# A change to a kernel

A Trainium2 kernel in raw Bass. Each change is traced through the code before it is run; then its result is given, and at the end why.

## The inputs

From the reference program:

~~~python
D_MODEL = 1024
BATCH = 1
SEQ = 512
DEPTH = 2
N_MIXERS = 2
N_A_LAYERS = (DEPTH + 1) // 2
N_B_LAYERS = DEPTH // 2
EPS = 1e-6
HG_HEADS = 6
HG_KDIM = 128
HG_VDIM = 128
HG_CHUNK = 64
HG_F = HG_HEADS * HG_KDIM
HG_V = HG_HEADS * HG_VDIM
MLA_HEADS = 6
MLA_Q_LORA = 384
MLA_KV_LORA = 256
MLA_NOPE = 128
MLA_ROPE = 64
MLA_QK = MLA_NOPE + MLA_ROPE
MLA_VDIM = 128
ROPE_THETA = 10000.0
Q_BLOCK = 128
MEM_LEN = 256
MEM_HEADS = 4
MEM_HDIM = 64
MEM_W = MEM_HEADS * MEM_HDIM
MIX_W = 768
OUT_W = MIX_W + MEM_W
HG_IN_W = 2 * HG_F + 2 * HG_V + MEM_W
MLA_IN_W = MLA_Q_LORA + MLA_KV_LORA + MLA_ROPE + MEM_W
D_FF = 2816
CONV_W = 3
DEPTH_2 = 1
CTX_LEN = 256
GRID_W = 64
W_CONV = 512
W_FNO = 512
N_FGROUPS = 4
N_HEADS = 8
HEAD_DIM = 64
W_ATTN = N_HEADS * HEAD_DIM
WIN_H = 8
WIN_W = 16
Q_BLOCK_W = 16
K_BLOCK_W = 2 * WIN_W
N_BRANCH = 3
NEG_INF = -1e30
D_IN = 4 * W_CONV + 2 * W_FNO + 4 * W_ATTN + N_BRANCH * D_MODEL
KV_LO = 4 * W_CONV + 2 * W_FNO + W_ATTN
def setup_inputs(seed=0):
    out = dict(first_inputs(seed))
    for name, value in second_inputs(seed + 1).items():
        if name != "x":
            out[name + "_2"] = value
    return out
def setup_inputs(seed=0):
    import zlib
    import numpy as np
    out = dict(_drawn_inputs(seed))
    spreads = {}
    factors = {'mix_norm_g': 3.416,
     'ffn_norm_g': 2.847,
     'mem_norm_g': 8.0,
     'mem_q_norm_g': 8.0,
     'mem_k_norm_g': 8.0,
     'conv_b': 2.941,
     'hg_lb_logits': 2.729,
     'hg_out_norm_g': 4.768,
     'mla_qa_norm_g': 8.0,
     'mla_kva_norm_g': 8.0,
     'mla_q_norm_g': 8.0,
     'mla_k_norm_g': 8.0,
     'ctx_2': 8.0,
     'c_ctx_2': 3.944,
     'norm_g_2': 5.454,
     'b_ada_2': 8.0,
     'b_in_2': 8.0,
     'b_conv_2': 64.0,
     'rpb_2': 200.0,
     'w_br_c_2': 2.769}
    for name, (base, spread) in spreads.items():
        noise = np.random.default_rng([zlib.crc32(name.encode()), seed]).standard_normal(out[name].shape)
        drawn = base * np.exp(spread * noise) if base else spread * noise
        out[name] = __import__('jax').numpy.asarray(drawn.astype(out[name].dtype))
    for name, factor in factors.items():
        out[name] = (out[name] * factor).astype(out[name].dtype)
    return out
~~~

## The kernel

This version passes the check below. Parts that the changes do not touch are left out, as marked.

~~~python
from contextlib import ExitStack
import numpy as np
import concourse.bass as bass
from concourse import mybir
from concourse.alu_op_type import AluOpType as ALU
F32, F32R, U32, I32 = mybir.dt.float32, mybir.dt.float32r, mybir.dt.uint32, mybir.dt.int32
ACT = mybir.ActivationFunctionType
AX = mybir.AxisListType.X
P, T, D, KC = 128, 512, 1024, 8
NMEM = 256
FF = 2816
FC = FF // P
HH = 6
# ... lines 14 to 70 left out
def build(nc, dr, out):
# ... lines 72 to 106 left out
    hq, hk, hb, hgate = (w(n, k, [P, HH, T]) for n, k in (("hq", 0), ("hk", 12), ("hb", 24), ("hgate", 36)))
    hv = w("hv", 48, [P, 4, HH * P])
    hA = w("hA", 60, [P, HH, T])
# ... lines 110 to 113 left out
    hS = w("hS", 24, [P, 3, HH, P])
# ... lines 115 to 120 left out
    mqn, mqr, mkn, mkr = (w("mqn", 16, [P, HH, T]), w("mqr", 28, [P, 3, T]), w("mkn", 34, [P, HH, T]),
# ... lines 122 to 124 left out
    mv = at("mv", HR, [P, 4, HH * P])
# ... lines 126 to 131 left out
    oh1, ol1 = w("oh1", 16, [P, HH, T], F32R), w("ol1", 34, [P, HH, T], F32R)
# ... lines 133 to 163 left out
    ps = nc.alloc_psum_tensor("ps", [P, 8, T], F32)
# ... lines 165 to 177 left out
    with ExitStack() as ctx:
# ... lines 179 to 191 left out
        yn_ready, hn_sq, hn_mm, hn_rstd, hn_done = (sem(n) for n in ("yn_ready", "hn_sq", "hn_mm", "hn_rstd", "hn_done"))
# ... lines 193 to 196 left out
        st_tr, st_ta, st_td, st_kv, st_s = (sem(n) for n in ("st_tr", "st_ta", "st_td", "st_kv", "st_s"))
# ... lines 198 to 304 left out
        def _(pe):
# ... lines 306 to 520 left out
                            t, u = slice(c * P, c * P + 64), slice(c * P + 64, c * P + P)
                            if k == 0:
                                last = mm(ps[:, h, c * P:(c + 1) * P], hk[:, h, c * P:(c + 1) * P], hq[:, h, c * P:(c + 1) * P],
                                          start=True, stop=True)
                            elif k < 7:
                                mm(ps[0:64, h, t], hk[:, h, t], hq[:, h, t], start=True, stop=True)
                                last = mm(ps[64:128, h, u], hk[:, h, u], hq[:, h, u], start=True, stop=True)
                            else:
                                last = mm(ps[0:64, h, u], hk[:, h, t], hq[:, h, u], start=True, stop=True)
                    last.then_inc(lv_mm, 1)
                s, b = S_Z0B + 3 + k // 2, k % 2
                if b == 0:
                    pe.wait_ge(emptied, s)
                    pe.wait_ge(lo_ready, s + 1)
                last = three(ps[:, 6 + b, :], wv(s % 2, 256, off=b * P), hv_(), 8)
                if b:
                    last.then_inc(used, 1)
            pe.wait_ge(lv_cp, 16)
            for j in range(2):
                hn_sums(H_QM0 + j, [whole("b64")])
            def key_transposes(n):
                pe.wait_ge(lv_k, 13 + n // 3)
                if n >= 2:
                    pe.wait_ge((st_ta, st_td)[n % 2], n // 2)
                for c in range(3):
                    last = nc.tensor.transpose(ps[:, n % 2, c * P:(c + 1) * P], hk[:, n, c * P:(c + 1) * P], cc("ident"))
                last.then_inc(st_tr, 1)
            def key_values(n):
                pe.wait_ge((st_ta, st_td)[n % 2], n // 2 + 1)
                if n >= 2:
                    pe.wait_ge(st_s, n - 1)
                else:
                    pe.wait_ge(emptied, S_O0)
                for c in range(3):
                    last = mm(ps[:, 6 + n % 2, c * P:(c + 1) * P], hkT[:, n, c, :], hv[:, c, n * P:(n + 1) * P],
                              start=True, stop=True)
                last.then_inc(st_kv, 1)
            def head_out(h):
                pe.wait_ge(st_s, h + 1)
                if h >= 2:
                    pe.wait_ge(ho_u, h - 1)
                    pe.wait_ge(ho_sq, h - 1)
                for c in range(4):
                    t = slice(c * P, (c + 1) * P)
                    last = mm(ps[:, 2 + h % 2, t], hv[:, c, h * P:(h + 1) * P], hA[:, h, t], start=True, stop=(c == 0))
                    if c:
                        last = mm(ps[:, 2 + h % 2, t], hS[:, c - 1, h, :], hq[:, h, t], start=False, stop=True)
                last.then_inc(ho_mm, 1)
            def head_sum(h):
                pe.wait_ge(ho_sq, h + 1)
                if h >= 2:
                    pe.wait_ge(y_lo, Y0_ORDER.index(h - 2) + 1)
                else:
                    pe.wait_ge(hn_done, H_QM0 + h + 1)
                mm(ps[:, 4 + h % 2, :], cc("ones"), sqbuf(h), start=True, stop=True).then_inc(ho_sum, 1)
            def mem_scores(n):
                t = slice(n % 4 * P, n % 4 * P + P)
                for e in range(2):
                    r = slice(64 * e, 64 * e + 64)
                    last = mm(ps[:, e, 0:NMEM], qm0[r, n // 4, t], km0[r, n // 4, :], start=True, stop=True)
                last.then_inc(e_sc, 1)
            def mem_transposes(n):
                if n == 0:
                    pe.wait_ge(st_s, HH)
                else:
                    pe.wait_ge(e_pt, n)
                for e in range(2):
                    pe.wait_ge(e_pn, 2 * n + e + 1)
                    for c in range(2):
                        last = nc.tensor.transpose(ps[:, 6, (2 * e + c) * P:(2 * e + c + 1) * P], prm0[n % 2][:, e, c * P:(c + 1) * P], cc("ident"))
                last.then_inc(e_tp, 1)
            def mem_values(n):
                t = slice(n % 4 * P, n % 4 * P + P)
                pe.wait_ge(e_pt, n + 1)
                if n == 4:
                    pe.wait_ge(y_lo, Y0_ORDER.index(6) + 1)
                for c in range(2):
                    for e in range(2):
                        h = 2 * (n // 4) + e
                        last = mm(ps[64 * e:64 * e + 64, 7, t], vm0[:, c, h * 64:(h + 1) * 64], ptm0[:, e, c, :],
# ... lines 601 to 611 stand in the diff
                if n < 5:
                    head_out(n + 1)
                if n < 6:
                    head_sum(n)
                else:
                    if n == 6:
                        pe.wait_ge(ho_u, 6)
                        pe.wait_ge(ho_sq, 6)
                        pe.wait_ge(lo_ready, S_O0 + 1)
                    out_part(S_O0, 2 * n - 12, 2 * n - 10, Y0_ORDER, y_lo, 0, y0_act)
                if n:
                    mem_transposes(n - 1)
                if n < 7:
                    pe.wait_ge(e_ex, 2 * n + 2)
                    mem_scores(n + 1)
                if n:
                    mem_values(n - 1)
            pe.wait_ge(e_ex, 16)
            out_rest(S_O0, Y0_ORDER, y_lo, 0, y0_act)
            def ffn(S_U, S_D, layer):
                slot_loop(S_U, 22, plain, raw=(2 * layer + 1, 2 * layer + 1, S_U - 1))
                pe.wait_ge(f_lo, 22 * layer + 11)
                with pe.Fori(0, 4) as i:
                    for n in range(2):
                        s = S_D + 2 * n
                        pe.wait_ge(emptied, 4 * i + (s - 2))
                        for hf in range(2):
                            pe.wait_ge(lo_ready, 4 * i + (s + hf + 1))
                            if n == 0 and hf == 1:
                                pe.wait_ge(f_lo, 22 * layer + 22)
                            par = (s + hf) % 2
                            for k in range(11):
                                for m, (a, b) in enumerate(((0, 0), (0, 1), (1, 0))):
                                    last = mm(ps[:, 4 + n, :], (whi, wlo)[a][:, par, k * P:(k + 1) * P],
                                              (gh, gl)[b][:, 11 * hf + k, :],
                                              start=(hf == 0 and k == 0 and m == 0), stop=(hf == 1 and k == 10 and m == 2))
                            last.then_inc(used, 1)
            ffn(S_U0, S_D0, 0)
            raw_slot(S_Z1, 2, 2, S_Z1 - 2)
            pe.wait_ge(emptied, S_Z1)
            pe.wait_ge(lo_ready, S_Z1 + 2)
            plain((S_Z1 + 1) % 2).then_inc(used, 1)
            for j in range(2):
                hn_sums(H_QM1 + j, [whole("b64")])
            pe.wait_ge(emptied, S_Z1 + 1)
            pe.wait_ge(lo_ready, S_Z1 + 3)
            plain(S_Z1 % 2).then_inc(used, 1)
            s = S_Z1 + 3
            pe.wait_ge(emptied, S_Z1 + 2)
            pe.wait_ge(lo_ready, s + 1)
            for b in range(2):
                last = three(ps[:, 2 * (s % 2) + b, :], wv(s % 2, 256, off=b * P), hv_(), 8)
                if b == 0:
                    hn_sums(H_C1, [whole("ones")] * 3)
            last.then_inc(used, 1)
            def job(pr, k):
                i = place(pr, k)
                bank = FB + i % 2
                s = S_UQ + 2 * pr
                if i < 2:
                    pe.wait_ge(emptied, S_Z1 + 3)
                else:
                    bp, bk = FLAT[i - 2]
                    if bk == 8:
                        pe.wait_ge(m_rs, bp + 1)
                    elif bk in (5, 6):
                        pe.wait_ge(v_ev, 2 * bp + bk - 4)
                    else:
                        pe.wait_ge(m_ev, taken(bp, bk))
                if k < 3:
                    if k == 0:
                        pe.wait_ge(lo_ready, s + 1)
                        pe.wait_ge(nl_lo, 3)
                    last = three(ps[:, bank, :], wv(s % 2, 384, off=k * P), lambda a, c: (lh, ll)[a][:, c, :], 3)
                    if k == 2:
                        last.then_inc(used, 1)
                elif k < 5:
                    if k == 3:
                        pe.wait_ge(lo_ready, s + 2)
                        pe.wait_ge(nl_lo, 5)
                    last = three(ps[:, bank, :], wv((s + 1) % 2, 512, off=(k - 3) * P), lambda a, c: (lh, ll)[a][:, 3 + c, :], 2)
                elif k < 7:
# ... lines 694 to 1035 left out
        def _(act):
# ... lines 1037 to 1092 left out
            act.wait_ge(k_in, 16)
            conv_upto(1)
            rnorm(0, ps[:, 7, :], rstdn[:], 1.0 / D, cc("e1"))
            conv_upto(2)
            for n in range(8):
                act.wait_ge(ev, 8 + n // 2 + 1)
                if n >= 2:
                    act.wait_ge(msq_added, n - 1)
                A(msq[:, n % 2, :], memT[:, n, :], ACT.Square).then_inc(msq_ready, 1)
            load_ada(3)
            load_ada(4)
            conv_upto(3)
            rnorm(1, ps[:, 4, 0:NMEM], msq[:, 2, :], 1.0 / D, cc("e1"))
            load_ada(5)
            load_ada(6)
            conv_upto(4)
            for a in range(7, 10):
                load_ada(a)
            conv_upto(5)
            load_ada(10)
            load_ada(11)
            for l in range(2):
                conv_upto(5 + l)
                for k in range(8):
                    hi(mh[l][:, k, :], wd=NMEM)
            conv_upto(7)
            def hn_sq_(r, tiles):
                for j, (wait, x) in enumerate(tiles):
                    i = HN_AT[r] + j
                    if wait:
                        wait()
                    if i >= 2:
                        act.wait_ge(hn_mm, i - 1)
                    A(sqbuf(i), x, ACT.Square).then_inc(hn_sq, 1)
            def hn_ln(r, scale, eps):
                act.wait_ge(hn_mm, HN_AT[r + 1])
                if r >= 2:
                    act.wait_ge(hn_done, r - 1)
                link(A(rst(r), ps[:, 4 + r % 2, :], ACT.Ln, bias=eps, scale=scale))
                A(rst(r), rst(r), ACT.Exp, scale=-0.5).then_inc(hn_rstd, 1)
            for l in range(2):
                conv_upto(S_M + 2 * l + 2)
                hn_sq_(H_KM + l, [(lambda: act.wait_ge(emptied, S_M + 2 * l + 1), (km0, km1)[l][:].rearrange("p a b -> p (a b)"))])
                conv_upto(S_M + 2 * l + 3)
            for l in range(2):
                hn_ln(H_KM + l, 1.0 / 64, cc("e1"))
            act.wait_ge(g_dve, 1)
            A(lbx[:, 0:18], lbx[:, 0:18], ACT.Exp).then_inc(g_act, 1)
            A(hk[:], hk[:], ACT.Sigmoid).then_inc(g_act, 1)
            A(hq[:], hq[:], ACT.Silu).then_inc(g_act, 1)
            for s in range(S_Z0B + 2, S_Z0B + 6):
                conv_upto(s)
            act.wait_ge(emptied, S_Z0B + 4)
            for j in range(2):
                hn_sq_(H_QM0 + j, [(None, qm0[:, j, :])])
            conv_upto(S_O0)
            act.wait_ge(emptied, S_Z0B + 6)
            A(hgate[:, 0:4, :], hgate[:, 0:4, :], ACT.Silu).then_inc(g_act, 1)
            def keys_by_token(n):
                act.wait_ge(st_tr, n + 1)
                A(hkT[:, n, 0:3, :], ps[:, n % 2, 0:3 * P].rearrange("p (c k) -> p c k", k=P), ACT.Copy).then_inc(st_ta, 1)
            def query_root(j):
                b = ps[:, 4 + j, :]
                act.wait_ge(hn_mm, HN_AT[H_QM0 + j + 1])
                link(A(b, b, ACT.Ln, bias=cc("e64"), scale=1.0))
                A(b, b, ACT.Exp, scale=-0.5).then_inc(hn_rstd, 1)
            def head_square(h):
                act.wait_ge(ho_mm, h + 1)
                if h >= 2:
                    act.wait_ge(ho_sum, h - 1)
                A(sqbuf(h), ps[:, 2 + h % 2, :], ACT.Square).then_inc(ho_sq, 1)
            def head_hi(h):
                act.wait_ge(y_t, h + 1)
                A(oh0[:, h, :], ps[:, 4 + h % 2, :], ACT.Copy).then_inc(y_hi, 1)
            def mem_hi(hp):
                act.wait_ge(e_pv, 4 * hp + 4)
                A(oh0[:, 6 + hp, :], ps[:, 7, :], ACT.Copy).then_inc(y_hi, 1)
            keys_by_token(0)
            act.wait_ge(emptied, S_O0)
            A(hgate[:, 4:6, :], hgate[:, 4:6, :], ACT.Silu).then_inc(g_act, 1)
# ... lines 1173 to 1180 stand in the diff
                    act.wait_ge(e_mx, n + 1)
                    if n >= 2:
                        act.wait_ge(e_tp, n - 1)
                    for e in range(2):
                        c = 2 * (n % 2) + e
                        A(prm0[n % 2][:, e, :], ps[:, e, 0:NMEM], ACT.Exp, bias=nmx[:, c:c + 1],
                          accum_out=sm[:, c:c + 1]).then_inc(e_ex, 1)
                if 1 <= n < 7:
                    head_hi(n - 1)
                if n == 5:
                    mem_hi(0)
                if n < 5:
                    head_square(n + 1)
                b = ps[:, 4 + n % 2, :]
                if n < 6:
# ... lines 1196 to 1202 stand in the diff
                conv_upto(S + 1)
                conv_upto(S + 2)
                for j in range(4):
                    conv_upto(S + j + 1)
                    for k in (2 * j, 2 * j + 1):
                        i = 8 * n + k
                        if k == 6:
                            act.wait_ge(half_taken, n // 2 + 1)
                        else:
                            act.wait_ge(emptied, S + j + 1)
                        if g:
                            hi_x(g, k)
                        act.wait_ge(sq_added, i - 1)
                        A(tb[k % 2], xT[:, k, :], ACT.Square).then_inc(sq_ready, 1)
                state["conv"] += S + 5 < NS
            out_proj(S_O0, 1, "ffn0")
            nc.scalar.preload_act_table_set("natural_log_exp_and_others")
            rnorm(2, ps[:, 7, :], rstdn[:], 1.0 / D, cc("e1"))
            def ffn_up(S, layer):
                cw, cb = VOFF[f"cw{layer}"], VOFF[f"cb{layer}"]
                b0 = 22 * layer
                conv_upto(S + 1)
                act.wait_ge(hi_ready, S + 2)
                with act.Fori(0, 11) as i:
                    for u in range(2):
                        s = S + u
                        par = s % 2
                        conv(s + 2, i)
                        act.wait_ge(f_lo, 2 * i + b0)
                        for ab in range(2):
                            act.wait_ge(f_sc, 4 * i + (2 * b0 + 2 * u + ab + 1))
                            col = cb + 22 * ab + u
                            wc = cw + 88 + 22 * ab + u
                            A(scr[:, 2 * u + ab, :], ps[:, 2 * par + ab, :], ACT.Identity, bias=vec[:, bass.ds(2 * i + col, 1)],
                              scale=vec[:, bass.ds(2 * i + wc, 1)]).then_inc(f_acc, 1)
                        act.wait_ge(f_conv, 2 * i + (b0 + u + 1))
                        A(scr[:, 2 * u, :], scr[:, 2 * u, :], ACT.Silu).then_inc(f_silu, 1)
                        act.wait_ge(f_g, 2 * i + (b0 + u + 1))
                        A(gh[:].rearrange("p c t -> p (c t)")[:, bass.ds((2 * i + u) * T, T)], scr[:, 2 * u, :],
                          ACT.Copy).then_inc(f_hi, 1)
                state["conv"] = S + 24
            def ffn_down(S, n, g=None):
                for k in range(8):
                    for j in (1, 2):
                        conv_upto(S + 2 * k + j)
                    act.wait_ge(emptied, S + 2 * k + 2)
                    if g:
                        hi_x(g, k)
                    i = 8 * n + k
                    act.wait_ge(sq_added, i - 1)
                    A(tb[k % 2], xT[:, k, :], ACT.Square).then_inc(sq_ready, 1)
                state["conv"] += 1
            ffn_up(S_U0, 0)
            ffn_down(S_D0, 2, "mix1")
            act.wait_ge(used, S_Z1)
            act.dma_start(posi[:], bass.AP(tensor=dr["pos"].tensor, offset=0, ap=[[0, P], [1, T]])).then_inc(pos_in, 16)
            nc.scalar.preload_act_table_set("natural_log_exp_and_others")
            rnorm(3, ps[:, 7, :], rstdn[:], 1.0 / D, cc("e1"))
            act.wait_ge(hi_ready, S_Z1 + 2)
            conv_upto(S_Z1 + 2)
            for j, dst in enumerate((sinT, cosT)):
                act.wait_ge(rp_d, j + 1)
                A(dst[:], posf[:, j, :], ACT.Sin).then_inc(rp_a, 1)
            nc.scalar.preload_act_table_set("natural_log_exp_and_others")
            def lat_hi(c):
                A(lh[:, c - 2, :], z1[:, c, :], ACT.Copy, scale=vv("qa", c - 2) if c < 5 else vv("kva", c - 5)).then_inc(nl_hi, 1)
            def hn_square(i, x):
                act.wait_ge(hn_mm, i - 1)
                A(sqbuf(i), x, ACT.Square).then_inc(hn_sq, 1)
            i0 = HN_AT[H_QM1]
            act.wait_ge(emptied, S_Z1 + 1)
            hn_square(i0, z1[:, 0, :])
            hn_square(i0 + 1, z1[:, 1, :])
            conv_upto(S_Z1 + 3)
            act.wait_ge(emptied, S_Z1 + 2)
            lat_hi(2)
            lat_hi(3)
            for j in range(2):
                hn_ln(H_QM1 + j, 1.0, cc("e64"))
            i0 = HN_AT[H_C1]
# ... lines 1283 to 1478 left out
        def _(dve):
# ... lines 1480 to 1599 left out
            l3 = vv("lb", 0, 18).rearrange("p (r h) -> p r h", h=HH)
            mxl, e3, sl = lbx[:, 18:24], lbx[:, 0:18].rearrange("p (r h) -> p r h", h=HH), lbt
            link(TT(mxl, l3[:, 0, :], l3[:, 1, :], ALU.max))
            link(TT(mxl, mxl, l3[:, 2, :], ALU.max))
            TT(e3, l3, mxl.unsqueeze(1).to_broadcast([P, 3, HH]), ALU.subtract).then_inc(g_dve, 1)
            take_z0(S_Z0B)
            dve.wait_ge(g_act, 1)
            link(TT(sl, e3[:, 0, :], e3[:, 1, :], ALU.add))
            link(TT(sl, sl, e3[:, 2, :], ALU.add))
            link(V.reciprocal(sl, sl))
            link(TT(lbt, e3[:, 0, :], sl, ALU.mult))
            link(TS(oml, lbt, -1.0, 1.0, ALU.mult, ALU.add))
            dve.wait_ge(g_act, 2)
            for h in range(HH):
                last = TS(hb[:, h, :], hk[:, h, :], oml[:, h:h + 1], lbt[:, h:h + 1], ALU.mult, ALU.add)
            last.then_inc(g_dve, 1)
            dve.wait_ge(g_dve, 2)
            TS(hk[:], hb[:], -1.0, 1.0, ALU.mult, ALU.add).then_inc(g_dve, 1)
            take_z0(S_Z0B + 1)
            take_z0(S_Z0B + 2)
            SC = float(P) ** -0.5
            dve.wait_ge(g_act, 3)
            for k in range(8):
                for hf in range(2):
                    dve.wait_ge(lv_mm, 2 * k + hf + 1)
                    if k == 0:
                        for h in range(3 * hf, 3 * hf + 3):
                            last = STT(out=hA[:, h, :].rearrange("p (c t) -> p c t", t=P), in0=ps[:, h, :].rearrange("p (c t) -> p c t", t=P),
                                       scalar=SC, in1=cc("ident").unsqueeze(1).to_broadcast([P, 4, P]), op0=ALU.mult, op1=ALU.mult)
                        last.then_inc(lv_cp, 1)
                        q = hq[:, 3 * hf:3 * hf + 3, :]
                        STT(out=q, in0=q, scalar=SC, in1=hb[:, 3 * hf:3 * hf + 3, :], op0=ALU.mult, op1=ALU.mult).then_inc(lv_q, 1)
                        continue
                    h = 1 << k - 1
                    if k > 1:
                        dve.wait_ge(lv_t, 2 * k + hf - 3)
                    right = pairs(hq, hf, h)[:, :, h:2 * h]
                    TT(right, right, spread(pairs(hb, hf, h)[:, :, h - 1:h], h), ALU.mult).then_inc(lv_q, 1)
                    n, l = 64 // h, 7 - k
                    msk = cc("lvl", 64 * l, 64).bitcast(U32).rearrange("p (g t) -> p g t", t=h)
                    src = ps[:, 3 * hf:3 * hf + 3, :].rearrange("p a t -> p (a t)").rearrange("p (c g t) -> p c g t", c=12, t=2 * h)[:, :, :, h:2 * h]
                    dst = hA[:, 3 * hf:3 * hf + 3, :].rearrange("p a t -> p (a t)").rearrange("p (c g t) -> p c g t", c=12, t=2 * h)[:, :, :, h:2 * h]
                    V.copy_predicated(dst, msk.unsqueeze(1).to_broadcast([P, 12, n, h]), src).then_inc(lv_cp, 1)
                if k % 2:
                    take_z0(S_Z0B + 3 + k // 2)
            dve.wait_ge(lv_t, 14)
            link(V.tensor_copy(chunk_decay.rearrange("p (h c) -> p h c", c=4), hb[:].rearrange("p h (c t) -> p h c t", t=P)[:, :, :, P - 1]))
            def keys_by_token(n):
                dve.wait_ge(st_tr, n + 1)
                V.tensor_copy(hkT[:, n, 0:3, :], ps[:, n % 2, 0:3 * P].rearrange("p (c k) -> p c k", k=P)).then_inc(st_td, 1)
            def states(n):
                dve.wait_ge(st_kv, n + 1)
                for c in range(3):
                    kvp = ps[:, 6 + n % 2, c * P:(c + 1) * P]
                    if c == 0:
                        ins = copy(hS[:, 0, n, :], kvp)
                    else:
                        ins = STT(out=hS[:, c, n, :], in0=hS[:, c - 1, n, :], scalar=chunk_decay[:, n * 4 + c:n * 4 + c + 1], in1=kvp,
                                  op0=ALU.mult, op1=ALU.add)
                    if c < 2:
                        link(ins)
                ins.then_inc(st_s, 1)
            def query_norm(j):
                dve.wait_ge(hn_rstd, H_QM0 + j + 1)
                STT(out=qm0[:, j, :], in0=qm0[:, j, :], scalar=vv("mq0"), in1=ps[:, 4 + j, :], op0=ALU.mult, op1=ALU.mult).then_inc(hn_done, 1)
            def gated(h):
                dve.wait_ge(ho_mm, h + 1)
                if h in (0, 4):
                    dve.wait_ge(g_act, 4 + h // 4)
                if h >= 2:
                    dve.wait_ge(y_t, h - 1)
                dve.wait_ge(ho_sq, h + 1)
                TT(tb[h % 2], ps[:, 2 + h % 2, :], hgate[:, h, :], ALU.mult).then_inc(ho_u, 1)
            def head_norm(h):
                b = ps[:, 4 + h % 2, :]
                dve.wait_ge(ho_rs, h + 1)
                dve.wait_ge(ho_u, h + 1)
                STT(out=b, in0=tb[h % 2], scalar=vv("hgo"), in1=b, op0=ALU.mult, op1=ALU.mult).then_inc(y_t, 1)
            def low(k, bank_, n):
                dve.wait_ge(y_hi, n + 1)
                TT(ol0[:, k, :], ps[:, bank_, :], oh0[:, k, :].bitcast(F32), ALU.subtract).then_inc(y_lo, 1)
            keys_by_token(1)
            states(0)
# ... lines 1683 to 1700 stand in the diff
                    dve.wait_ge(e_ex, 2 * n + 2)
                    link(V.reciprocal(rc[:, c:c + 2], sm[:, c:c + 2]))
                    for e in range(2):
                        x = prm0[n % 2][:, e, :]
# ... lines 1705 to 1721 stand in the diff
                dve.wait_ge(sq_ready, sq_count[s])
                dve.wait_ge(raw_ready[s % 2], 16 * (s // 2 + 1))
                V.tensor_copy(whi[:, s % 2, :], wraw[:, s % 2, :]).then_inc(hi_ready, 1)
            sq_count = {S_O0 + 5: 16, S_D0 + 17: 24, S_O1 + 5: 32, S_D1 + 17: 40}
            def out_proj(S, n, gate=None, nx=None, g=None):
                def use(k):
                    if g:
                        lo_x(nx, g, k)
                    add_sq(n, k)
                def update(s, k):
                    x = xT[:, k, :]
                    if gate is None:
                        return TT(x, x, bank(s, k % 2), ALU.add)
                    return STT(out=x, in0=bank(s, k % 2), scalar=gate(k), in1=x, op0=ALU.mult, op1=ALU.add)
                for j in range(3):
                    empty(S + j)
                    update(S + j, 2 * j)
                    update(S + j, 2 * j + 1).then_inc(emptied, 1)
                    for k in (2 * j - 2, 2 * j - 1):
                        if k >= 0:
                            use(k)
                for k in (4, 5):
                    use(k)
                dve.wait_ge(half_used, n // 2 + 1)
                update(S + 3, 6).then_inc(half_taken, 1)
                use(6)
                empty(S + 3)
                update(S + 3, 7).then_inc(emptied, 1)
                use(7)
                if S + 5 < NS:
                    round_slot(S + 5)
            out_proj(S_O0, 1, nx=1, g="ffn0")
            def ffn_up(S, layer):
                cw = VOFF[f"cw{layer}"]
                b0 = 22 * layer
                dve.wait_ge(rstd_ready, 2 * layer + 3)
                with dve.Fori(0, 11) as i:
                    for u in range(2):
                        s = S + u
                        par = s % 2
                        n = 2 * b0 + 2 * u
                        a, b = scr[:, 2 * u, :], scr[:, 2 * u + 1, :]
                        pa, pb = ps[:, 2 * par, :], ps[:, 2 * par + 1, :]
                        dve.wait_ge(used, 2 * i + (s + 1))
                        TT(pa, pa, rstdn[:], ALU.mult).then_inc(f_sc, 1)
                        TT(pb, pb, rstdn[:], ALU.mult).then_inc(f_sc, 1)
                        def tap(dst, src, d, col, sm_):
                            STT(out=dst[:, d:T], in0=src[:, 0:T - d], scalar=vec[:, bass.ds(2 * i + col, 1)], in1=dst[:, d:T],
                                op0=ALU.mult, op1=ALU.add).then_inc(sm_, 1)
                        dve.wait_ge(f_acc, 4 * i + (n + 1))
                        tap(a, pa, 1, cw + 44 + u, f_tap)
                        dve.wait_ge(f_acc, 4 * i + (n + 2))
                        tap(b, pb, 1, cw + 44 + 22 + u, f_tap)
                        dve.wait_ge(f_tap, 4 * i + (n + 1))
                        tap(a, pa, 2, cw + u, f_conv)
                        dve.wait_ge(f_tap, 4 * i + (n + 2))
                        tap(b, pb, 2, cw + 22 + u, emptied)
                        dve.wait_ge(f_silu, 2 * i + (b0 + u + 1))
                        dve.wait_ge(emptied, 2 * i + (s + 1))
                        TT(a, a, b, ALU.mult).then_inc(f_g, 1)
                        dve.wait_ge(f_hi, 2 * i + (b0 + u + 1))
                        sl_ = bass.ds((2 * i + u) * T, T)
                        TT(gl[:].rearrange("p c t -> p (c t)")[:, sl_], a,
                           gh[:].rearrange("p c t -> p (c t)")[:, sl_].bitcast(F32), ALU.subtract).then_inc(f_lo, 1)
            def ffn_down(S, n, nx=None, g=None):
                def use(k):
                    if g:
                        lo_x(nx, g, k)
                    add_sq(n, k)
                dve.wait_ge(f_lo, 22 * (n // 2))
                for k in range(8):
                    empty(S + 2 * k + 1)
                    x = xT[:, k, :]
                    TT(x, x, ps[:, 4 + k % 2, :], ALU.add).then_inc(emptied, 2)
                    if k:
                        use(k - 1)
                use(7)
                round_slot(S + 17)
            ffn_up(S_U0, 0)
            ffn_down(S_D0, 2, 2, "mix1")
# ... lines 1802 to 2207 left out
~~~

## The check

Each version is built for the chip and then run in the instruction-level simulator with its race detector on. The run must end, and the outputs must be finite and agree with the reference within bounds. A version can fail by a data race, a semaphore race, a deadlock, NaN or inf, wrong values, a read of memory that it has not written, or a refusal by the build. The simulator fills memory that was never written with NaN and refuses most reads of bytes that still belong to an earlier tile. The race detector takes semaphore waits and drains, with what follows from them, as order. Queue order serves between TensorE's matmuls and transposes, except in the row-tile case below; on another engine it does not order a compute instruction's write after an earlier compute instruction's read, whatever the distance. It also counts as data races, when nothing orders them, two engines on one PSUM bank and 32-partition quadrant, reads included; two matmuls from different row tiles of one tiling mode into one bank and quadrant; and two Pool instructions in which different Q7 cores both read or both write the same 16 partitions, the cores being counted from each operand's start partition. A wait on an engine's compute instruction covers its earlier compute instructions. Most reads of SBUF or PSUM bytes last written under another tensor's name are refused, padding included.

## Change 1, to the kernel above

~~~diff
--- before.py
+++ after.py
@@ -601,11 +601,15 @@
                                   start=(c == 0), stop=(c == 1))
                 last.then_inc(e_pv, 1)
             key_transposes(0)
-            for n in range(HH):
-                if n + 1 < HH:
-                    key_transposes(n + 1)
+            for n in range(3):
+                key_transposes(n + 1)
                 key_values(n)
+            key_transposes(4)
             head_out(0)
+            key_values(3)
+            key_transposes(5)
+            key_values(4)
+            key_values(5)
             pe.wait_ge(hn_done, H_QM0 + 2)
             mem_scores(0)
             for n in range(9):
@@ -1173,8 +1177,8 @@
             nc.scalar.preload_act_table_set("natural_log_exp_and_others")
             keys_by_token(2)
             query_root(0)
+            query_root(1)
             keys_by_token(4)
-            query_root(1)
             head_square(0)
             for n in range(9):
                 if n < 8:
@@ -1196,7 +1200,7 @@
                     act.wait_ge(ho_sum, n + 1)
                     link(A(b, b, ACT.Ln, bias=cc("e1"), scale=1.0 / P))
                     A(b, b, ACT.Exp, scale=-0.5).then_inc(ho_rs, 1)
-                if n == 4:
+                if n == 5:
                     conv_upto(S_O0 + 1)
             mem_hi(1)
             def out_proj(S, n, g=None):
@@ -1683,18 +1687,19 @@
             keys_by_token(3)
             states(1)
             keys_by_token(5)
+            query_norm(0)
+            query_norm(1)
             states(2)
-            query_norm(0)
             states(3)
-            query_norm(1)
+            gated(0)
             states(4)
-            states(5)
-            gated(0)
             for n in range(9):
                 if n < 8:
                     c = 2 * (n % 2)
                     dve.wait_ge(e_sc, n + 1)
                     V.tensor_reduce(nmx[:, c:c + 2], ps[:, 0:2, 0:NMEM], AX, ALU.max, negate=True).then_inc(e_mx, 1)
+                if n == 0:
+                    states(5)
                 if 1 <= n < 7:
                     head_norm(n - 1)
                 if n < 8:
@@ -1705,17 +1710,18 @@
                         TS(x, x, rc[:, c + e:c + e + 1], None, ALU.mult).then_inc(e_pn, 1)
                 if n < 5:
                     gated(n + 1)
-                if 1 <= n < 6:
-                    low(n - 1, 4 + (n - 1) % 2, n - 1)
                 if n == 5:
+                    low(4, 4, 4)
                     low(6, 7, 5)
-                if n == 6:
-                    low(5, 5, 6)
                 if n:
                     dve.wait_ge(e_tp, n)
                     if n >= 2:
                         dve.wait_ge(e_pv, n - 1)
                     V.tensor_copy(ptm0[:].rearrange("p e c t -> p (e c t)"), ps[:, 6, :]).then_inc(e_pt, 1)
+                if 1 <= n < 5:
+                    low(n - 1, 4 + (n - 1) % 2, n - 1)
+                if n == 6:
+                    low(5, 5, 6)
             low(7, 7, 7)
             def round_slot(s):
                 dve.wait_ge(used, s - 1)
~~~

### Trace

1. Hunks in order.
 - PE: the key loop becomes kt(0); (kt1,kv0),(kt2,kv1),(kt3,kv2); kt4; head_out(0); kv3; kt5; kv4; kv5. It touches banks 0/1, 2 and 6/7, and st_tr, st_ta, st_td, st_kv, st_s, ho_mm.
 - ACT: `query_root(1)` goes ahead of `keys_by_token(4)`. It touches banks 5 and 0, and hn_rstd, st_ta.
 - ACT: `conv_upto(S_O0 + 1)` moves from n=4 to n=5.
 - DVE prologue: both `query_norm` calls go before states(2), and gated(0) goes between states(3) and states(4).
 - DVE loop: states(5) moves into trip 0, after the first `tensor_reduce`.
 - DVE loop: low(0..3) and low(5) move behind the ptm0 copy. low(4) and low(6) stay ahead of it at n=5.

2. Can the PE prologue stall? kt(4) waits st_ta ≥ 2, from `keys_by_token(0)` and `(2)`, which ACT issues before either root. head_out(0) waits st_s ≥ 1, from states(0). kv(3) waits st_td ≥ 2 (tokens 1 and 3) and st_s ≥ 2 (states(1)). On DVE all of these precede `keys_by_token(5)`. kt(5) waits st_td ≥ 2, already met, and raises st_tr to 6, which releases DVE's token 5. The cycle that might have formed here is absent.

3. kv(4) waits st_ta ≥ 3 and st_s ≥ 3. Token 4 on ACT follows both roots. The roots wait `hn_mm` for `hn_sums(H_QM0 + j)`, which PE issued before the first kt. states(2) on DVE follows both norms, which wait `hn_rstd` up to H_QM0+2 from those roots. kv(5) waits st_td ≥ 3 (token 5) and st_s ≥ 4 (states(3), fed by kv(3)). It does not need states(4) or gated(0), so PE goes on to mem_scores(0).

4. gated(0) on DVE waits ho_mm ≥ 1 (head_out(0), now early), g_act ≥ 4 and ho_sq ≥ 1. head_square(0) on ACT needs only token 4 (st_tr 5) before it, then ho_mm 1. states(4) waits st_kv 5. In trip 0, `dve.wait_ge(e_sc, 1)` is met because mem_scores(0) needs only kv(5) and hn_done H_QM0+2, and both norms are done. states(5) waits st_kv 6, already reached. No cycle here.

5. Does head_out(0) read finished data? It reads hA and hq, last written by DVE under lv_q and lv_cp; `pe.wait_ge(lv_cp, 16)` covers DVE's earlier instructions. hv is covered by `pe.wait_ge(emptied, S_O0)` in kv(0). hS[:, 0..2, 0, :] is covered by st_s ≥ 1, because the increment sits on the c=2 instruction. Bank 2 was last read by the level copies, covered by lv_cp 16. On that bank head_square(0) waits ho_mm, and gated(0) waits ho_sq, so ACT and DVE do not read it together.

6. Banks 6/7 with states(5) delayed: kv(3) overwrites bank 7 after st_s 2, kv(4) bank 6 after st_s 3, and kv(5) bank 7 after st_s 4. The next writer of bank 6 is mem_transposes(0), which has `pe.wait_ge(st_s, HH)`. The next writer of bank 7 is mem_values(0), behind the same wait. So states(5), still reading bank 7 in trip 0, is protected. PE reaches that wait in trip 1, and st_s becomes 6 in DVE trip 0 before anything needing PE trip 1.

7. Banks 0/1: mem_scores(0) overwrites what tokens 4 and 5 read. kv(4) waited st_ta 3 and kv(5) st_td 3, both earlier on PE. The ACT exps of trip 0 may now run beside states(5), but they read banks 0/1 and write prm0 and sm, while states(5) uses bank 7, hS and chunk_decay. Head outputs in loop trips still wait st_s h+1: head_out(4) at n=3 needs 5, long met.

8. Banks 4/5: query_root(1) on bank 5 may overlap query_norm(0) on bank 4, which are different banks. head_sum(0) and head_sum(1) wait hn_done H_QM0+1 and +2. sqbuf(0) in head_square(0): the roots have waited for the QM0 sums that read it.

9. Do the earlier writes to tb[0] and sqbuf(0) hit operands of kv(3..5)? kv reads hkT and hv. The addresses of tb, sqbuf and hkT stand in omitted lines. The printed code gives no overlap, so nothing can be charged on it.

10. Moved lows: is there a cycle with head_sum? head_sum(n) for n ≥ 2 waits for low(n-2), now at the end of DVE trip n-1. For n=2, low(0) in trip 1 follows the wait e_tp ≥ 1, from mem_transposes(0) in PE trip 1. For n=5, low(3) in trip 4 follows e_tp ≥ 4 (mem_transposes(3), PE trip 4) and e_pv ≥ 3 (mem_values(2), PE trip 3). Both precede head_sum(5). y_hi ≥ n comes from head_hi(n-1) in the same ACT trip, after y_t from head_norm(n-1) early in the DVE trip.

11. At n=5, low(4,4,4) and low(6,7,5) remain before the e_tp wait. PE trip 5 mem_values(4) waits `y_lo` for entry 6, so low(6) must not sit behind anything that needs mem_values(4). It needs y_hi 6: mem_hi(0), on e_pv 4, from mem_values(3) in PE trip 4. In trip 6 the DVE copy waits e_pv 5, from mem_values(4), satisfiable. low(5,5,6) then takes y_hi 7 from head_hi(5) in ACT trip 6. The emission order stays 0,1,2,3,4,6,5,7, so the y_lo counts keep their meaning.

12. Does the late low(5) block out_part? Trips 6, 7 and 8 take entries 0-1, 2-3 and 4-5. Entry position 6 belongs to out_rest. Bank 5 at that time has no other printed user in the loop. The body of out_part is omitted.

13. conv_upto(S_O0+1) at ACT trip 5 comes after the root of head 5, which needs ho_sum 6 from PE trip 5. The printed PE wait `pe.wait_ge(lo_ready, S_O0 + 1)` at n == 6 counts slots only through S_O0, which the earlier `conv_upto(S_O0)` converts. PE trip 5 needs ACT only for e_ex 12 (the trip-5 exps), y_hi (head_hi and mem_hi(0), all before the conv) and head_square(5) in trip 4. No dependence of trip 5 on the conv is printed. Its inner waits are in omitted lines, but the conv order is unchanged.

14. Semaphores: each of st_s, hn_rstd, hn_done, st_ta, st_td and y_lo keeps one incrementing engine, with counts in the same order. No new operand kind or shape appears. The `link` calls within states(n) stay in place.

15. Forecast: no fault is found. The riskiest new overlap is states(5) reading bank 7 after mem_scores(0) has been issued; it is closed by `pe.wait_ge(st_s, HH)` in mem_transposes(0). The remaining doubt is a hidden alias of tb or sqbuf with hkT. The version should pass.

Verdict before the run: it passes the check (chance of passing: 88 in 100).

### Result

The version passed the check. It also gave the right result on a Trainium2 chip.

## Why change 1 passed

A near version failed with a data race:

~~~text
PsumBankConflict: PSUM bank conflict (core 0): PE WRITE(ps) and the earlier Activation READ(ps) both use PSUM bank 0, partitions 0-31, and nothing orders them: the earlier instruction is Activation instruction #99 and engine PE is only synchronized with Activation instructions through #98.
Prior Instruction I-7422 : ACT Activation wait:S[st_tr]>=5 out=[dt.float32@hk_76_set+2048:[[3072, 128], [1, 384]]] in=[dt.float32@ps_set:[[4096, 128], [1, 384]], 0, 1, 0] func=ActivationFunctionType.Copy  update:S[st_ta]++1
[cut]
~~~

From that version to this one:

~~~diff
--- before.py
+++ after.py
@@ -609,8 +609,8 @@
             key_values(3)
             key_transposes(5)
+            key_values(4)
+            key_values(5)
             pe.wait_ge(hn_done, H_QM0 + 2)
             mem_scores(0)
-            key_values(4)
-            key_values(5)
             for n in range(9):
                 if n < 5:
~~~

The tightest place is PSUM bank 0 at `mem_scores(0)`. Its e=0 matmul writes `ps[:, e, 0:NMEM]`, the bank that ACT's `keys_by_token(4)` reads through `ps[:, n % 2, 0:3 * P]`.

The change puts `query_root(1)` before that read. `pe.wait_ge(hn_done, H_QM0 + 2)` therefore covers ACT only through the root. What covers the read is `pe.wait_ge((st_ta, st_td)[n % 2], n // 2 + 1)` in `key_values(4)`, st_ta ≥ 3, which PE passes before `mem_scores(0)`.

The near version issued `mem_scores(0)` before `key_values(4)` and `key_values(5)`. Its message names ACT #99, the copy waiting st_tr ≥ 5, and says PE is synchronized only through #98, likely the last instruction of `query_root(1)`. Bank 1 did not depend on the order there: DVE's `keys_by_token(5)` precedes both norms, so hn_done covers it.

In the kernel before the change, both the earlier `key_values(4)` and a root issued after token 4 ordered the bank 0 read.

The rule, in the message and the PSUM page of the Trainium skill, is that two engines must not be on one bank and quadrant unordered, reads included. On banks 6 and 7, the delayed `states(5)` is held by `pe.wait_ge(st_s, HH)`.

The trace in hindsight. The forecast was right. Step 7 decided it: it names the overwrite of banks 0/1 and closes it with st_ta 3 and st_td 3, the first being exactly what the near version had not yet waited for. Step 15 ranks bank 7 under `states(5)` as the riskiest place; the nearer one was bank 0, since step 3 saw token 4 behind both roots but did not add that hn_done no longer covers it. Step 9 rested on left-out addresses for tb, sqbuf and hkT, step 12 on the body of `out_part`, step 13 on the inner waits of `conv_upto`; the pass settles those doubts for the simulator, and on the chip it shows only a right result.

To carry over. When one engine's PSUM read is moved behind the instruction whose semaphore used to cover it, recheck the next TensorE write to that bank: find the wait already passed at that point that reaches the read itself.
